# A change to a kernel

A Trainium2 kernel in raw Bass. Each change is traced through the code before it is run; then its result is given, and at the end why.

## The inputs

From the reference program:

~~~python
D_MODEL = 1024
BATCH = 1
SEQ = 256
DEPTH = 1
SB_HEADS = 8
SB_HEAD_DIM = 64
SB_WIDTH = SB_HEADS * SB_HEAD_DIM
SB_BLOCK = 128
POOL_WINDOWS = (2, 4, 8, 16)
POOL_GROUPS = 4
POOL_GROUP_DIM = 64
POOL_WIDTH = POOL_GROUPS * POOL_GROUP_DIM
GM_GROUPS = 4
GM_GROUP_DIM = 64
GM_WIDTH = GM_GROUPS * GM_GROUP_DIM
GM_CHUNK = 128
N_BRANCH = 3
D_FF = 4 * D_MODEL
RMS_EPS = 1e-6
IN_SIZES = (SB_WIDTH, SB_WIDTH, SB_WIDTH, POOL_WIDTH, GM_WIDTH, GM_WIDTH, N_BRANCH * D_MODEL)
D_IN = sum(IN_SIZES)
IN_SPLITS = tuple(int(s) for s in np.cumsum(IN_SIZES)[:-1])
DEPTH_2 = 2
N_MIXERS = 2
N_CONV_LAYERS = (DEPTH_2 + 1) // 2
N_ATTN_LAYERS = DEPTH_2 // 2
N_HEADS = 16
HEAD_DIM = D_MODEL // N_HEADS
MOBA_BLOCK = 256
MOBA_TOP_K = 3
Q_CHUNK = 64
CONV_WIDTH = 31
D_FF_2 = 4 * D_MODEL
N_MOD = 6
EPS = 1e-6
_drawn_inputs = setup_inputs
def setup_inputs(seed=0):
    out = dict(first_inputs(seed))
    for name, value in second_inputs(seed + 1).items():
        if name != "x":
            out[name + "_2"] = value
    return out
def setup_inputs(seed=0):
    import zlib
    import numpy as np
    out = dict(_drawn_inputs(seed))
    spreads = {}
    factors = {'gm_gain': 4.664,
     'b_spatial': 3.01,
     'mix_norm_g_2': 3.805,
     'conv_b_in_2': 8.0,
     'conv_dw_b_2': 8.0,
     'conv_ln_g_2': 4.692,
     'conv_ln_b_2': 8.0,
     'conv_b_out_2': 8.0,
     'attn_q_norm_g_2': 8.0,
     'attn_k_norm_g_2': 8.0}
    for name, (base, spread) in spreads.items():
        noise = np.random.default_rng([zlib.crc32(name.encode()), seed]).standard_normal(out[name].shape)
        drawn = base * np.exp(spread * noise) if base else spread * noise
        out[name] = __import__('jax').numpy.asarray(drawn.astype(out[name].dtype))
    for name, factor in factors.items():
        out[name] = (out[name] * factor).astype(out[name].dtype)
    return out
~~~

## The kernel

This version passes the check below. Parts that the changes do not touch are left out, as marked.

~~~python
from contextlib import ExitStack
import numpy as np
import concourse.bass as bass
from concourse import mybir
ALU = mybir.AluOpType
ACT = mybir.ActivationFunctionType
AX = mybir.AxisListType
F32 = mybir.dt.float32
F32R = mybir.dt.float32r
I32 = mybir.dt.int32
P = 128
SEQ = 256
TT = SEQ // P
D = 1024
KT = D // P
UNIT = 2048
RING = 4
EPS = 1e-6
# ... lines 19 to 22 left out
SB_HEADS = 8
AT_HEADS = 16
TAPS = 31
PAD = TAPS - 1
# ... lines 27 to 32 left out
U_OUT = 25
U_MLP = (29, 73, 121)
# ... lines 35 to 41 stand in the diff
                  ("conv_dw_b", 8), ("conv_ln_g", 8), ("conv_ln_b", 8), ("pool_scale", 2), ("c", 8)):
    PARAMS[_name] = (_at, _n)
# ... lines 44 to 51 stand in the diff
    c[:, C_ID:C_ID + P] = np.eye(P)
    c[:, C_ONE:C_ONE + P] = 1.0
    c[:, C_TRI:C_TRI + P] = i[:, None] > i[None, :]
    c[:, C_M01:C_M01 + P] = i[:, None] < i[None, :]
    c[:, C_KEEP:C_KEEP + P] = i[:, None] <= i[None, :]
    c[:, C_NEG:C_NEG + P] = np.where(i[:, None] < i[None, :], 0.0, NEG)
# ... lines 58 to 64 stand in the diff
        inv[HD * (g % 2):HD * (g % 2) + HD, g // 2] = 1.0 / np.minimum(t, float(w))
    return c, inv.reshape(P, 2 * SEQ)
def build_kernel(nc, x, w_in, w_pool, pool_scale, gm_gain, w_spatial, b_spatial, w_br_sb, w_br_pool,
# ... lines 68 to 73 left out
    with ctx:
# ... lines 75 to 81 left out
        def area(name, n):
            start = size[0]
            size[0] += n
            def at(tile, offset, shape, dt=F32):
                assert offset + nbytes(shape) <= n, (name, tile)
                return nc.alloc_sbuf_tensor_at(tile, shape, dt, offset=start + offset)
            return at
# ... lines 89 to 91 left out
        X = place("X", [P, TT, D])
        hTh = place("hTh", [P, KT, SEQ], F32R)
        hTl = place("hTl", [P, KT, SEQ], F32R)
        hid_area = area("hid", 16384)
        cst = place("cst", [P, C_END])
        pcol = place("pcol", [P, N_PCOL])
        modT = place("modT", [P, 96])
        cond = place("cond", [P, 16])
        stat = place("stat", [P, 352])
        zero_r = place("zero_r", [P, P], F32R)
        qk_gain = place("qk_gain", [P, 2])
# ... lines 103 to 109 stand in the diff
        ada_raw = ada_area("ada_raw", 0, [P, 2, 4, 512])
        ada_acc = acc_area("ada_acc", 0, [P, 512])
# ... lines 112 to 115 left out
        diag_n = big("diag_n", 0, [P, TT, P])
        junk_act = big("junk_act", 1024, [P, TT, 2, 512])
        junk_dve = big("junk_dve", 9216, [P, 512])
        y_tmp = big("y_tmp", 12288, [P, D])
# ... lines 120 to 126 stand in the diff
        kT = big("kT", 28672, [P, 4, SEQ])
        gv_sq = big("gv_sq", 16384, [P, SEQ])
# ... lines 129 to 136 left out
        pa = row_area("pa", 4224, [P, 2, 16 + SEQ])
        pb = row_area("pb", 6400, [P, 2, 16 + SEQ])
# ... lines 139 to 150 stand in the diff
        aS = hid_area("aS", 0, [P, 4, 2, 384])
        aT = big("aT", 24576, [P, 2, 2, 384])
        qT2 = ada_area("qT2", 0, [P, KT, SEQ])
        kT2 = ada_area("kT2", 8192, [P, KT, SEQ])
        ps = ctx.enter_context(nc.psum_tensor("ps", [P, 8, 512], F32))
        ident = cst[:, C_ID:C_ID + P]
        ones = cst[:, C_ONE:C_ONE + P]
        tri = cst[:, C_TRI:C_TRI + P]
        m01 = cst[:, C_M01:C_M01 + P]
# ... lines 160 to 165 stand in the diff
        def sem(name):
            return ctx.enter_context(nc.semaphore(name))
# ... lines 168 to 170 left out
        used = sem("used")
        ada_landed = [sem(f"ada_landed{i}") for i in range(2)]
        ada_step = sem("ada_step")
# ... lines 174 to 177 left out
        par_in = [sem("par_in_first"), sem("par_in_rest")]
# ... lines 179 to 184 left out
        dve_chain = sem("dve_chain")
# ... lines 186 to 197 left out
        diag_ok = sem("diag_ok")
# ... lines 199 to 202 left out
        hT_lo = sem("hT_lo")
# ... lines 204 to 219 left out
        z_done = sem("z_done")
# ... lines 221 to 232 left out
        two_merged = sem("two_merged")
        merged = sem("merged")
# ... lines 235 to 246 stand in the diff
        cs_sig = sem("cs_sig")
        cs_y = sem("cs_y")
# ... lines 249 to 276 left out
        def pool_step(pool, u):
            n, slot = u + RING, u % RING
            pool.wait_ge(hi_made, n + 1)
            pool.wait_ge(lo_made, n)
            nc.gpsimd.tensor_tensor(lo[:, slot], raw[:, slot], hi[:, slot].bitcast(F32),
                                    ALU.subtract).then_inc(lo_made, 1)
        def act_step(act, u, j=None):
            act.wait_ge(used, u + 1)
            if not isinstance(u, int) or u + RING < N_UNITS:
                split_hi(act, u + RING, slot_of(u, j))
        def dve_step(dve, u, j=None, turn=False):
            if not isinstance(u, int) or u + RING < N_UNITS:
                split_lo(dve, u + RING, slot_of(u, j), turn)
        def slot_of(u, j):
            return (u if j is None else j) % RING
        def load(sp, n, src, j=None):
            slot = slot_of(n, j)
            if not isinstance(n, int) or n >= RING:
                sp.wait_ge(lo_made, n - (RING - 1))
            dst = raw[:, slot].rearrange("p (k n) -> p k n", k=src.shape[1])
            sp.dma_start(dst, src).then_inc(raw_landed[slot], 16)
        def rows3(w):
            return w.rearrange("(k p) n -> p k n", p=P)
        def unit_w(pe, u, j, act_h, act_l, k0, bank, first, nk=4, half=None):
# ... lines 301 to 304 left out
            for k4 in range(0, nk, 4):
                if k4 and half is not None:
                    pe.wait_ge(*half)
                for ct in range(UNIT // nk // P):
                    o = ps[:, bank + ct // 2, (ct % 2) * SEQ:(ct % 2 + 1) * SEQ]
                    c = slice(ct * P, (ct + 1) * P)
                    for k in range(k4, k4 + 4):
                        mm(pe, o, wh[:, k, c], act_h[:, k0 + k], first and k == 0 and ct % 2 == 0)
                        mm(pe, o, wh[:, k, c], act_l[:, k0 + k])
                        last = mm(pe, o, wl[:, k, c], act_h[:, k0 + k])
# ... lines 315 to 321 stand in the diff
            wl = lo[:, slot].rearrange("p (k n) -> p k n", k=nk)
            parts = UNIT // nk // cols
            for tt in range(TT):
                t = slice(tt * P, (tt + 1) * P)
                for c in range(parts):
# ... lines 327 to 332 stand in the diff
                if final and tt == 0:
                    last.then_inc(tile0_done, 1)
            last.then_inc(used, 1)
        def transposes(pe, src, ready, diag=None):
# ... lines 337 to 349 left out
        def hT_act(act, fill, b, scale, bias, mod=None):
            if mod is None:
                for k in range(KT):
                    act.wait_ge(tr_done, 4 * fill + k // 2 + 1)
                    nc.scalar.activation(hTh[:, k], tr_bank(k), ACT.Identity, bias=bias(k),
                                         scale=scale(k)).then_inc(hT_hi, 1)
                return
            for f in (0, 2):
                act.wait_ge(tr_done, 4 * fill + f + 1)
                for k in (2 * f, 2 * f + 1):
                    nc.scalar.activation(whole[:, k], tr_bank(k), ACT.Identity, bias=bias(k),
                                         scale=scale(k)).then_inc(whole_act, 1)
# ... lines 362 to 367 left out
        def hT_dve(dve, fill, b, scale, bias, mod=None):
# ... lines 369 to 392 left out
        def link(dve, ins):
            links["dve"] += 1
            ins.then_inc(dve_chain, 1)
            dve.wait_ge(dve_chain, links["dve"])
        def link_act(act, ins):
            links["act"] += 1
            ins.then_inc(act_chain, 1)
            act.wait_ge(act_chain, links["act"])
# ... lines 401 to 404 left out
        def rsqrt(dve, y, ss, v, a, n, ss2=None):
            if ss2 is None:
                link(dve, nc.vector.tensor_scalar(a, ss, 1.0 / n, EPS, ALU.mult, ALU.add))
            else:
                link(dve, nc.vector.scalar_tensor_tensor(out=a, in0=ss, scalar=EPS, in1=ss2, op0=ALU.add,
                                                         op1=ALU.add))
            nc.vector.tensor_scalar(y.bitcast(I32), a.bitcast(I32), 1, None,
                                    ALU.logical_shift_right).then_inc(dve_chain, 1)
            links["dve"] += 1
            link(dve, nc.vector.tensor_scalar(v, a, -0.5, None, ALU.mult))
            link(dve, nc.vector.tensor_scalar(y.bitcast(I32), y.bitcast(I32), -1.0, RSQRT_MAGIC,
                                              ALU.mult, ALU.add))
            for _ in range(3):
                link(dve, nc.vector.tensor_tensor(a, y, y, ALU.mult))
                link(dve, nc.vector.tensor_tensor(a, a, v, ALU.mult))
                link(dve, nc.vector.scalar_tensor_tensor(out=y, in0=a, scalar=1.5, in1=y, op0=ALU.add,
                                                         op1=ALU.mult))
        N_SS, N_Y, N_A, N_V = stat[:, 0:2], stat[:, 8:10], stat[:, 16:18], stat[:, 24:26]
        LN_EXP, SIGMOIDS = "natural_log_exp_and_others", "sigmoid_and_others"
        def halves(t, tt):
            return t[:, tt, 0:512], t[:, tt, 512:D]
        def ss_col(post, c, tt=0, n=1):
            at = 4 * post + 2 * c + tt
            return stat[:, at:at + n]
        def rstd_col(post, tt=0, n=1):
            at = 8 + 2 * post + tt
            return stat[:, at:at + n]
        def rstd(dve, post, tt=0, n=1):
# ... lines 433 to 457 left out
        def norm_act(act, norm, fill, b, free, scale, bias, mod=None, before=None):
# ... lines 459 to 485 left out
        def diagonals_dve(dve):
            i2, y2 = ident.unsqueeze(1).broadcast_to([P, TT, P]), rstd_col(0, 0, TT).unsqueeze(2)
            nc.vector.tensor_tensor(diag_n[:], i2, y2.broadcast_to([P, TT, P]), ALU.mult).then_inc(diag_ok, 1)
# ... lines 489 to 493 left out
        def norm_dve(dve, norm):
            if norm == 0:
                dve.wait_ge(x_in, 16)
            else:
                dve.wait_ge(x_ver, 2 * norm)
            square_last(dve)
            dve.wait_ge(ss_act, 3 * norm + 3)
            rstd_fast(dve, NORM_ROOT[norm], 0, 0, TT)
            diagonals_dve(dve)
        def dve_inc(s, n=1):
            nc.vector.sem_inc(s, n)
        def stay_warm(n, bank=7):
            for _ in range(n):
                nc.tensor.matmul(ps[:, bank, 0:P], ones, ident, start=True, stop=True)
        def norm_pe(pe, norm):
            if norm == 4:
                pe.wait_ge(row_kept, 2)
            stay_warm((16, 34, 36, 14, 14, 14)[norm])
            transposes(pe, lambda tt, k: X[:, tt, k * P:(k + 1) * P],
                       [(diag_ok, norm + 1 + (norm > 2))] * 2, diag_n)
        def y_bank(tt, c):
            return ps[:, 2 * tt + c]
        def y_half(tt, c):
            return halves((y_tmp, sqr)[tt][:].unsqueeze(1), 0)[c]
        def y_ready(eng, which, last, tt, c):
            if c == 0:
                eng.wait_ge(used, last)
            elif tt == 0:
                eng.wait_ge(tile0_done, which + 1)
            else:
                eng.wait_ge(used, last + 1)
        QUARTERS = ((0, 0), (1, 0), (0, 1), (1, 1))
        def post_act(act, which, last):
            nc.scalar.preload_act_table_set(LN_EXP)
            for tt, c in QUARTERS:
# ... lines 529 to 531 left out
                nc.scalar.activation(junk_act[:, tt, c], y_bank(tt, c), ACT.Square,
                                     scale=D ** -0.5, accum_out=ss_col(1, c, tt)).then_inc(ss_post, 1)
# ... lines 534 to 548 left out
        def gated_dve(dve, which, last, row, norm=True):
            for tt, c in QUARTERS:
# ... lines 551 to 553 left out
                ins = nc.vector.tensor_tensor(x, x, y, ALU.add)
# ... lines 555 to 561 left out
        def gate_row(pe, layer, i):
            pe.wait_ge(ada_kept, (10, 18, 18, 24)[2 * layer + i] + 1)
            for k in range(KT):
                m = layer * 48 + (2, 5)[i] * 8 + k
                last = nc.tensor.matmul(ps[:, 6 + k // 4, (k % 4) * P:(k % 4 + 1) * P],
                                        modT[:, m:m + 1].broadcast_to([P, P]), ident,
                                        start=True, stop=True)
            last.then_inc(row_bc, 1)
        def keep_row(act, layer, i):
            act.wait_ge(row_bc, 2 * layer + i + 1)
            nc.scalar.activation((row_a, row_b)[i][:], pair(6).rearrange("p b n -> p (b n)"),
                                 ACT.Copy).then_inc(row_kept, 1)
        def hid(t, c):
            return t[:, 4 * (c % 2):4 * (c % 2) + 4]
        def mlp_pe(pe, m):
            u0 = U_MLP[m]
            pe.wait_ge(hT_lo, 8 * (2, 5, 8)[m] + 4)
            unit_w(pe, u0, None, hTh, hTl, 0, 4, True)
            pe.wait_ge(hT_lo, 8 * (2, 5, 8)[m] + 8)
            unit_w(pe, u0 + 1, None, hTh, hTl, 4, 4, False)
# ... lines 582 to 587 stand in the diff
                unit_w(pe, u, j, hTh, hTl, 0, 4, True)
# ... lines 589 to 639 left out
            def square(chunk, free):
                pool.wait_ge(relu_done, chunk + 1)
                if free:
                    pool.wait_ge(hid_lo, chunk)
                nc.gpsimd.tensor_tensor(sqr[:], relu[:], relu[:], ALU.mult).then_inc(sq_done, 1)
# ... lines 645 to 650 left out
        ADA_TAIL = ((9, 0, 9), (17, 0, 11), (23, 1, 11))
# ... lines 652 to 718 left out
        def mlp_sp(sp, m, w1, w2, ada_free):
            u0 = U_MLP[m]
            v1, v2 = rows3(w1), rows3(w2)
            def first(n, j, c, h):
                load(sp, n, v1[:, 4 * h:4 * h + 4, bass.ds(c * 512, 512)], j)
            def second(n, j, c, h):
                load(sp, n, v2[:, bass.ds(c * 4, 4), h * 512:h * 512 + 512], j)
            for h in range(2):
                first(u0 + h, u0 + h, 0, h)
            for h in range(2):
                first(u0 + 2 + h, u0 + 2 + h, 1, h)
            sp.wait_ge(*ada_free)
            for h in range(2):
                ada_load(sp, ADA_HEAD[m], h)
            for h in range(2):
                second(u0 + 4 + h, u0 + 4 + h, 0, h)
            with nc.sync.Fori(0, 3, 1) as i:
                n, s = 8 * i + (u0 + 6), u0 + 6
                for j in range(8):
                    c = 2 * i + (2, 1, 3, 2)[j // 2]
                    (first, second)[j // 2 % 2](n + j, s + j, c, j % 2)
                    if m < 2 and j % 2 == 0:
                        ada_load(sp, ada_loop(m, i)[j // 4], j // 2 % 2)
            for h in range(2):
                second(u0 + 30 + h, u0 + 30 + h, 7, h)
                ada_load(sp, ADA_TAIL[m], h)
# ... lines 745 to 755 left out
            return mod_shift(layer, vec + 1, k)
# ... lines 757 to 769 stand in the diff
                                           in1=csg[:, k % 2, 0], op0=ALU.add, op1=ALU.mult).then_inc(cs_y, 1)
        def conv_lo(dve, k):
            dve.wait_ge(cs_y, k + 1)
            dve.wait_ge(hT_hi, 32 + k + 1)
            nc.vector.tensor_tensor(hTl[:, k], cxc[:, k], hTh[:, k].bitcast(F32),
                                    ALU.subtract).then_inc(hT_lo, 1)
        def chunk_bank(g):
            return 2 * (g % 2)
# ... lines 778 to 783 left out
        def _(sp):
            sp.dma_start(X[:], x.rearrange("a (t p) d -> p (a t) d", p=P)).then_inc(x_in, 16)
# ... lines 786 to 794 stand in the diff
                sp.dma_start(gm_row[:], row(gm_gain[0])).then_inc(misc_in, 16)
# ... lines 796 to 805 left out
            for c in range(4):
                for h in range(2):
                    load(sp, 2 * c + h, win[:, 4 * h:4 * h + 4, 512 * c:512 * c + 512])
                    if c == 0 and h == 0:
                        sp.wait_ge(par_in[0], 16 * N_PAR_DMAS[0])
# ... lines 811 to 826 left out
            def square(first, w):
                for c in range(2):
# ... lines 829 to 841 stand in the diff
                         rows3(attn_w_qkv_2[0])[:, 4 * h:4 * h + 4, 512 * c:512 * c + 512])
# ... lines 843 to 851 left out
        def _(pe):
            pe.wait_ge(par_in[0], 16 * N_PAR_DMAS[0])
            pe.wait_ge(cst_in, 16)
            nc.tensor.transpose(ps[:, 0, 0:N_MISC], prow[0:N_MISC, 0], ident[0:N_MISC, 0:N_MISC]).then_inc(
                par_tr, 1)
# ... lines 857 to 864 stand in the diff
            for c, bank in ((0, 0), (1, 2)):
                if c == 0:
                    pe.wait_ge(hT_lo, 4)
                unit_w(pe, 2 * c, None, hTh, hTl, 0, bank, True)
                if c == 0:
                    pe.wait_ge(hT_lo, 8)
# ... lines 871 to 881 left out
            unit_x(pe, U_GV, None, hTh, hTl, 0, lambda tt, c: ps[:, 2, tt * SEQ:(tt + 1) * SEQ],
                   True, nk=8, cols=SEQ)
# ... lines 884 to 950 left out
            pe.wait_ge(br_done, 2)
            unit_x(pe, U_BR + 3, None, hidh, hidl, 6, lambda tt, c: ps[:, 2 * c + tt], True, nk=2)
            transposes(pe, lambda tt, k: gate[:, k // 4, tt, (k % 4) * P:(k % 4 + 1) * P],
                       [(merged, 1), (merged, 2)])
            def square(first, b, whole=False):
                for c in range(2):
                    for h in range(2):
                        if c == 0:
# ... lines 959 to 1006 stand in the diff
            def qkv(c, between=lambda: None):
                if c >= 2:
                    pe.wait_ge(qk_kept, c - 1)
                for h in range(2):
                    if c == 0:
                        pe.wait_ge(hT_lo, 48 + 4 * h + 4)
# ... lines 1013 to 1016 left out
            def qk_transposes(src, first):
                pe.wait_ge(qk_n, 1 + first // 4)
                for f in range(4):
                    if first + f >= 2:
                        pe.wait_ge(qk_T, first + f - 1)
# ... lines 1022 to 1080 left out
        def _(act):
# ... lines 1082 to 1150 left out
            for k in range(2):
                nc.scalar.activation(hidh[:, 4 + k], ps[:, 5, k * SEQ:(k + 1) * SEQ], ACT.Copy,
                                     scale=par("pool_scale", k)).then_inc(o_hi, 1)
# ... lines 1154 to 1158 left out
            act.wait_ge(used, U_BR)
# ... lines 1160 to 1165 left out
            post_act(act, 1, U_MLP[0] + 31)
            def mod_norm(norm, fill, b, free, layer, vec):
# ... lines 1168 to 1208 stand in the diff
                    act.wait_ge(cs_y, k)
                    nc.scalar.activation(hTh[:, k - 1], cxc[:, k - 1], ACT.Copy).then_inc(hT_hi, 1)
# ... lines 1211 to 1215 left out
            def keep_qkv(c, between=lambda: None):
# ... lines 1217 to 1220 left out
                if c < 4:
                    if c:
                        act.wait_ge(qk_ss, c)
                    nc.scalar.activation(qsq[:], pair(chunk_bank(c)), ACT.Square).then_inc(qk_sq, 1)
                nc.scalar.activation(dst[:, :, (c % 2) * 512:(c % 2 + 1) * 512], pair(chunk_bank(c)),
                                     ACT.Copy).then_inc(qk_kept, 1)
            def keep_T(dst, i, first):
                for f in range(4):
                    act.wait_ge(qk_tr, first + f + 1)
                    nc.scalar.activation(dst[:, 2 * f:2 * f + 2].rearrange("p k n -> p (k n)"),
                                         ps[:, 6 + f % 2], ACT.Copy,
                                         scale=qk_gain[:, i:i + 1]).then_inc(qk_T, 1)
# ... lines 1233 to 1263 left out
        def _(dve):
            nc.vector.sem_inc(ada_step, 8)
# ... lines 1266 to 1269 left out
            nc.vector.tensor_copy(pcol[:, 0:N_MISC], ps[:, 0, 0:N_MISC]).then_inc(par_ok, 1)
# ... lines 1271 to 1277 left out
            for u in range(8):
                if u in (2, 3, 5, 6):
                    ada_unit(dve, *((0, 0), (0, 1), (), (1, 0), (1, 1))[u - 2])
# ... lines 1281 to 1288 stand in the diff
                if u == 4:
                    ada_keep(dve, ADA_IN[0])
                if u == 3:
                    dve.wait_ge(used, 4)
# ... lines 1293 to 1370 left out
            for c in range(2):
                dve.wait_ge(used, U_BR + c + 1)
# ... lines 1373 to 1376 left out
            dve.wait_ge(used, U_BR + 3)
# ... lines 1378 to 1381 left out
            dve.wait_ge(used, U_BR + 4)
            for c in range(2):
# ... lines 1384 to 1386 left out
                nc.vector.tensor_tensor(gate[:, c], gate[:, c], g, ALU.add).then_inc(merged, 1)
            hT_dve(dve, 1, 1, None, None)
            for u in range(U_BR + 2, U_OUT):
                dve_step(dve, u)
            for u in range(U_OUT, U_OUT + 2):
                dve_step(dve, u)
            dve.wait_ge(row_a_in, 16)
# ... lines 1394 to 1399 stand in the diff
            def mod_scales(layer, vec):
# ... lines 1401 to 1410 left out
            post_dve(dve, 1, U_MLP[0] + 31, row_b)
# ... lines 1412 to 1461 stand in the diff
                if k >= 2:
# ... lines 1463 to 1538 left out
        def _(pool):
# ... lines 1540 to 1546 left out
            src = pp
            for g, w in enumerate(WINDOWS):
# ... lines 1549 to 1554 left out
                src = dst
            nc.gpsimd.tensor_tensor(pp[:, :, 16:], pool_mean[:], pp[:, :, 16:],
                                    ALU.subtract).then_inc(pool_in, 1)
            for c in range(2):
                pool.wait_ge(product_ok, c + 1)
                nc.gpsimd.tensor_tensor(gate[:, c], gate[:, c], gate[:, 2 + c], ALU.add).then_inc(two_merged, 1)
            pool.wait_ge(o_lo, 8)
            pool.dma_start(row_a[:], row(g_mix_post[0])).then_inc(row_a_in, 16)
# ... lines 1563 to 1570 stand in the diff
            link_pool(pool, nc.gpsimd.tensor_tensor(row_c[:], row_c[:], row_a[:], ALU.mult))
# ... lines 1572 to 1605 left out
~~~

## The check

Each version is built for the chip and then run in the instruction-level simulator with its race detector on. The run must end, and the outputs must be finite and agree with the reference within bounds. A version can fail by a data race, a semaphore race, a deadlock, NaN or inf, wrong values, a read of memory that it has not written, or a refusal by the build. The simulator fills memory that was never written with NaN and refuses most reads of bytes that still belong to an earlier tile.

## Change 1, to the kernel above

~~~diff
--- before.py
+++ after.py
@@ -35,7 +35,7 @@
 U_CIN, U_COUT = 61, 69
 U_QKV, U_WO = 105, 117
 N_UNITS = 153
-C_ID, C_ONE, C_TRI, C_M01, C_KEEP, C_NEG, C_DIST, C_END = 0, 128, 256, 384, 512, 640, 768, 1152
+C_ID, C_ONE, C_TRI, C_M01, C_KEEP, C_NEG, C_DIST, C_SEL, C_END = 0, 128, 256, 384, 512, 640, 768, 1152, 1184
 PARAMS = {}
 _at = 0
 for _name, _n in (("g_mix_pre", 8), ("g_ff_pre", 8), ("mix_g", 16), ("mlp_g", 16), ("conv_b_in", 16),
@@ -44,8 +44,14 @@
     _at += _n
 N_MISC = _at
 PARAMS["ada_b"] = (128, 96)
-PARAMS["conv_dw"] = (256, TAPS * KT)
-N_PCOL = 256 + TAPS * KT
+TAP_GROUPS = 8
+CH = 32
+STRIPS = P // CH
+N_CH = D // CH
+PARAMS["conv_dw"] = (256, TAP_GROUPS * N_CH)
+N_PCOL = 256 + TAP_GROUPS * N_CH
+U_COLS = PAD + SEQ + 2
+REP_COLS = 4 * (TAP_GROUPS - 1) + SEQ
 def shape_constants():
     c = np.zeros((P, C_END), np.float32)
     i = np.arange(P)
@@ -58,7 +64,8 @@
     near = np.where(i[None, :] <= i[:, None], i[None, :] - i[:, None], FAR)
     c[:, C_DIST:C_DIST + P] = near
     c[:, C_DIST + P:C_DIST + 2 * P] = i[None, :] - i[:, None] - P
-    c[:, C_DIST + 2 * P:] = near
+    c[:, C_DIST + 2 * P:C_SEL] = near
+    c[:, C_SEL:] = i[:, None] % CH == np.arange(CH)[None, :]
     inv = np.zeros((P, 2, SEQ), np.float32)
     t = np.arange(SEQ) + 1.0
     for g, w in enumerate(WINDOWS):
@@ -103,7 +110,7 @@
         ada_area = area("ada", 16384)
         row_area = area("rows", 12288)
         acc_area = area("acc", 2048)
-        big = area("big", 33792)
+        big = area("big", 33600)
         assert size[0] <= nc.sbuf_usable_end
         hidh = hid_area("hidh", 0, [P, 8, SEQ], F32R)
         hidl = hid_area("hidl", 8192, [P, 8, SEQ], F32R)
@@ -120,7 +127,8 @@
         relu = big("relu", 16384, [P, 4 * SEQ])
         sqr = big("sqr", 20480, [P, 4 * SEQ])
         whole = big("whole", 24576, [P, KT, SEQ])
-        prow = big("prow", 16384, [P, 4, P])
+        prow = big("prow", 16384, [P, 2, P])
+        dwrow = big("dwrow", 24576, [P, 2, P])
         wsrow = big("wsrow", 18432, [P, 4, P])
         gate = big("gate", 0, [P, 6, TT, 512])
         qT = big("qT", 24576, [P, 4, SEQ])
@@ -139,12 +147,17 @@
         gu = row_area("gu", 8576, [P, 2, SEQ])
         bsp = row_area("bsp", 10624, [P, 2, P])
         inv = big("inv", 22528, [P, 2, SEQ])
-        u_pad = big("u_pad", 0, [P, KT, PAD + SEQ])
-        cacc = big("cacc", 9152, [P, KT, SEQ])
-        cxc = big("cxc", 17344, [P, KT, SEQ])
-        csg = big("csg", 25536, [P, 2, 2, SEQ])
-        cmean = big("cmean", 29632, [P, SEQ])
-        dw_diag = ada_area("dw_diag", 0, [P, TAPS, P])
+        u_pad = big("u_pad", 0, [P, 2, 2, U_COLS])
+        taps4 = big("taps4", 4608, [P, 3, 2, STRIPS, REP_COLS])
+        cmean = big("cmean", 32064, [P, SEQ])
+        cacc = hid_area("cacc", 0, [P, KT, SEQ])
+        cxc = hid_area("cxc", 8192, [P, KT, SEQ])
+        cvar = hid_area("cvar", 14336, [P, SEQ])
+        ctmp = hid_area("ctmp", 15360, [P, SEQ])
+        csg = row_area("csg", 4096, [P, 2, 2, SEQ])
+        cshift = acc_area("cshift", 0, [P, SEQ])
+        crstd = acc_area("crstd", 1024, [P, SEQ])
+        dw_sel = ada_area("dw_sel", 0, [P, 2, TAP_GROUPS, 2 * STRIPS, CH])
         Qs = big("Qs", 0, [P, TT, D])
         Ks = big("Ks", 8192, [P, TT, D])
         Vs = big("Vs", 16384, [P, TT, D])
@@ -160,6 +173,7 @@
         keep = cst[:, C_KEEP:C_KEEP + P]
         neg = cst[:, C_NEG:C_NEG + P]
         dist = cst[:, C_DIST:C_DIST + 3 * P]
+        sel = cst[:, C_SEL:C_SEL + CH]
         def par(name, j=0, n=1):
             at = PARAMS[name][0] + j
             return pcol[:, at:at + n]
@@ -235,12 +249,19 @@
         pad_ok = sem("pad_ok")
         glu_sig = sem("glu_sig")
         u_ok = sem("u_ok")
-        conv_tap = sem("conv_tap")
-        diag_made = sem("diag_made")
-        diag_used = sem("diag_used")
+        dw_in = sem("dw_in")
+        dw_tr = sem("dw_tr")
+        dw_ok = sem("dw_ok")
+        taps_landed = [sem(f"taps_landed{i}") for i in range(3)]
+        sel_made = sem("sel_made")
+        conv_pe = sem("conv_pe")
         conv_kept = sem("conv_kept")
+        first_sum = sem("first_sum")
+        first_mean = sem("first_mean")
+        var_ok = sem("var_ok")
+        shift_ok = sem("shift_ok")
+        ln_guess = sem("ln_guess")
         cs_sum = sem("cs_sum")
-        cs_rstd = sem("cs_rstd")
         cs_sq = sem("cs_sq")
         cs_xc = sem("cs_xc")
         cs_ln = sem("cs_ln")
@@ -315,7 +336,7 @@
             last.then_inc(used, 1)
         def mm(pe, o, lhs, rhs, start=False):
             return nc.tensor.matmul(o, lhs, rhs, start=start, stop=False, skip_group_check=True)
-        def unit_x(pe, u, j, act_h, act_l, k0, outs, first, nk=4, cols=512, final=False):
+        def unit_x(pe, u, j, act_h, act_l, k0, outs, first, nk=4, cols=512, final=False, need=None):
             slot = slot_of(u, j)
             pe.wait_ge(lo_made, u + 1)
             wh = hi[:, slot].rearrange("p (k n) -> p k n", k=nk)
@@ -327,6 +348,8 @@
                     o = outs(tt, c)
                     n = slice(c * cols, (c + 1) * cols)
                     for k in range(nk):
+                        if need is not None and tt == 0 and c == 0:
+                            pe.wait_ge(hT_lo, need + k0 + k + 1)
                         mm(pe, o, act_h[:, k0 + k, t], wh[:, k, n], first and k == 0)
                         mm(pe, o, act_l[:, k0 + k, t], wh[:, k, n])
                         last = mm(pe, o, act_h[:, k0 + k, t], wl[:, k, n])
@@ -582,6 +605,8 @@
             for b in range(4):
                 nc.tensor.matmul(ps[:, b, 0:2], zero_r[:], zero_r[:, 0:2], start=True, stop=False,
                                  skip_group_check=True)
+            if m == 0:
+                pe.wait_ge(dw_ok, 1)
             ada_sum(pe, ADA_HEAD[m][0])
             def first(c, u, j, chunk):
                 pe.wait_ge(relu_done, chunk)
@@ -757,13 +782,13 @@
         PAR_SRC = (("g_mix_pre", g_mix_pre), ("g_ff_pre", g_ff_pre), ("mix_g", mix_norm_g_2),
                    ("mlp_g", mlp_norm_g_2), ("conv_b_in", conv_b_in_2), ("conv_dw_b", conv_dw_b_2),
                    ("conv_ln_g", conv_ln_g_2), ("conv_ln_b", conv_ln_b_2), ("pool_scale", pool_scale),
-                   ("c", c_2), ("ada_b", ada_b_2), ("conv_dw", conv_dw_2))
-        N_PAR_DMAS = (len(PAR_SRC) - 2, 4)
+                   ("c", c_2), ("ada_b", ada_b_2))
+        N_PAR_DMAS = (len(PAR_SRC) - 1, 2)
         N_MISC_DMAS = 10
-        CONV_PE = (5, 6, 7)
-        CONV_ROUNDS = ((0, 1), (2, 3), (4,))
-        GLU_AFTER = {(0, 13): 1, (0, 26): 2, (1, 8): 3}
-        PAR_REST = ((0, 96), (96, 124), (220, 124))
+        CHUNKS = 4
+        N_TAP_DMAS = STRIPS * STRIPS
+        def taps_in(c):
+            return taps_landed[c % 3], 16 * N_TAP_DMAS * (c // 3 + 1)
         def conv_silu(dve, k):
             dve.wait_ge(cs_sig, k + 1)
             nc.vector.scalar_tensor_tensor(out=cxc[:, k], in0=cxc[:, k], scalar=par("conv_ln_b", k),
@@ -786,9 +811,6 @@
             sp.dma_start(cst[:], consts).then_inc(cst_in, 16)
             def parameter_loads():
                 sp.dma_start(prow[0:96, 1], ada_b_2.rearrange("a (k p) -> (a k) p", p=P)).then_inc(par_in[1], 16)
-                v = conv_dw_2.rearrange("a t (k p) -> (a t k) p", p=P)
-                for g in range(2):
-                    sp.dma_start(prow[0:124, 2 + g], v[124 * g:124 * g + 124]).then_inc(par_in[1], 16)
                 sp.dma_start(wsrow[:], w_spatial[0].rearrange("g t p -> t g p")).then_inc(par_in[1], 16)
             def misc_loads():
                 sp.dma_start(inv[:], inv_count).then_inc(misc_in, 16)
@@ -829,13 +851,39 @@
                     for h in range(2):
                         load(sp, first + 2 * c + h, rows3(w)[:, 4 * h:4 * h + 4, 512 * c:512 * c + 512])
             square(U_OUT, w_out[0])
+            sp.wait_ge(z_done, SB_HEADS)
+            for q in range(TAP_GROUPS):
+                n = min(4, TAPS - 4 * q)
+                r = CH * (q % 4)
+                sp.dma_start(dwrow[r:r + CH, q // 4, 0:CH * n].rearrange("g (s c) -> g s c", c=CH),
+                             conv_dw_2[0, 4 * q:4 * q + n].rearrange("s (g c) -> g s c", c=CH)).then_inc(dw_in, 16)
             mlp_sp(sp, 0, w_ff_in[0], w_ff_out[0], (o_lo, 8))
+            def cin(c, h):
+                load(sp, U_CIN + 2 * c + h,
+                     rows3(conv_w_in_2[0])[:, :, D * h + SEQ * c:D * h + SEQ * c + SEQ])
+            def cout(c, h):
+                load(sp, U_COUT + 2 * h + c, rows3(conv_w_out_2[0])[:, 4 * h:4 * h + 4, 512 * c:512 * c + 512])
+            def spread(c):
+                sp.wait_ge(u_ok, 2 * c + 2)
+                if c == 3:
+                    sp.wait_ge(conv_pe, 1)
+                for j in range(STRIPS):
+                    for t in range(4):
+                        sp.dma_start(taps4[CH * t:CH * t + CH, c % 3, :, j, :],
+                                     u_pad[CH * j:CH * j + CH, c % 2, :, t:t + REP_COLS]).then_inc(
+                                         taps_landed[c % 3], 16)
             for c in range(4):
                 for h in range(2):
-                    load(sp, U_CIN + 2 * c + h,
-                         rows3(conv_w_in_2[0])[:, :, D * h + SEQ * c:D * h + SEQ * c + SEQ])
-            square(U_COUT, conv_w_out_2[0])
-            mlp_sp(sp, 1, mlp_w1_2[0], mlp_w2_2[0], (diag_used, TAPS * len(CONV_PE)))
+                    cin(c, h)
+            spread(0)
+            for c in range(2):
+                cout(c, 0)
+            spread(1)
+            for c in range(2):
+                cout(c, 1)
+            spread(2)
+            spread(3)
+            mlp_sp(sp, 1, mlp_w1_2[0], mlp_w2_2[0], (conv_pe, CHUNKS))
             for c in range(6):
                 for h in range(2):
                     load(sp, U_QKV + 2 * c + h,
@@ -857,8 +905,7 @@
             norm_pe(pe, 0)
             def other_parameters():
                 pe.wait_ge(par_in[1], 16 * N_PAR_DMAS[1])
-                for g, (at, n) in enumerate(PAR_REST):
-                    nc.tensor.transpose(ps[:, 7, at:at + n], prow[0:n, 1 + g], ident[0:n, 0:n])
+                nc.tensor.transpose(ps[:, 7, 0:96], prow[0:96, 1], ident[0:96, 0:96])
                 for g in range(4):
                     last = nc.tensor.transpose(ps[:, 6, g * P:(g + 1) * P], wsrow[:, g], ident)
                 last.then_inc(par_tr, 1)
@@ -959,48 +1006,66 @@
                             pe.wait_ge(hT_lo, 8 * b + (8 if whole else 4 * h + 4))
                         unit_x(pe, first + 2 * c + h, None, hTh, hTl, 4 * h,
                                lambda tt, _, c=c: y_bank(tt, c), h == 0, final=c == 1 and h == 1)
+            def square_by_rows(first, b):
+                for h in range(2):
+                    for c in range(2):
+                        unit_x(pe, first + 2 * h + c, None, hTh, hTl, 4 * h,
+                               lambda tt, _, c=c: y_bank(tt, c), h == 0, final=c == 1 and h == 1,
+                               need=8 * b if c == 0 else None)
             square(U_OUT, 1)
+            pe.wait_ge(dw_in, 16 * TAP_GROUPS)
+            for g in range(2):
+                last = nc.tensor.transpose(ps[:, 6, g * P:(g + 1) * P], dwrow[:, g], ident)
+            last.then_inc(dw_tr, 1)
             norm_pe(pe, 1)
             mlp_pe(pe, 0)
-            norm_pe(pe, 2)
-            pe.wait_ge(hT_lo, 28)
-            for c in range(4):
+            def conv_in(c):
                 if c >= 2:
                     pe.wait_ge(u_ok, 2 * (c - 1))
                 for h in range(2):
                     unit_w(pe, U_CIN + 2 * c + h, None, hTh, hTl, 0, chunk_bank(c) + h, True, nk=8,
                            half=(hT_lo, 32) if c == h == 0 else None)
-                if c == 0:
-                    gate_row(pe, 0, 0)
+            def conv(c):
+                pe.wait_ge(sel_made, c + 1)
+                pe.wait_ge(*taps_in(c))
+                for kk in range(2):
+                    for q in range(TAP_GROUPS):
+                        for j in range(STRIPS):
+                            last = mm(pe, ps[CH * j:CH * j + CH, 4 + c, kk * SEQ:(kk + 1) * SEQ],
+                                      dw_sel[:, c % 2, q, STRIPS * kk + j],
+                                      taps4[:, c % 3, kk, j, 4 * q:4 * q + SEQ], q == 0)
+                last.then_inc(conv_pe, 1)
+            def moments(c):
+                for k in (2 * c, 2 * c + 1):
+                    pe.wait_ge(cs_xc, k + 1)
+                    mm(pe, ps[:, 4, 0:SEQ], ones, cacc[:, k], k == 0)
+                for k in (2 * c, 2 * c + 1):
+                    pe.wait_ge(cs_sq, k + 1)
+                    last = mm(pe, ps[:, 4, SEQ:2 * SEQ], ones, cxc[:, k])
+                return last
+            norm_pe(pe, 2)
+            pe.wait_ge(hT_lo, 28)
+            conv_in(0)
+            gate_row(pe, 0, 0)
+            conv_in(1)
+            conv_in(2)
+            conv(0)
+            conv_in(3)
+            pe.wait_ge(conv_kept, 2)
+            for k in range(2):
+                last = mm(pe, ps[:, 4, 0:SEQ], ones, cacc[:, k], k == 0)
+            last.then_inc(first_sum, 1)
+            conv(1)
+            pe.wait_ge(first_mean, 1)
+            moments(0)
             pe.wait_ge(row_kept, 1)
-            for i, k in enumerate(CONV_PE):
-                pe.wait_ge(u_ok, k + 1)
-                for t in range(TAPS):
-                    pe.wait_ge(diag_made, TAPS * i + t + 1)
-                    mm(pe, ps[:, 4 + i, 0:SEQ], dw_diag[:, t], u_pad[:, k, t:t + SEQ],
-                       t == 0).then_inc(diag_used, 1)
-            for i, k in enumerate((0, 1, 2, 3, 5, 6, 4, 7)):
-                if k in CONV_PE:
-                    pe.wait_ge(conv_kept, k - 4)
-                elif k == 0:
-                    pe.wait_ge(conv_tap, 4 * TAPS)
-                elif k == 4:
-                    pe.wait_ge(conv_tap, 5 * TAPS + 1)
-                last = mm(pe, ps[:, 7, 0:SEQ], ones, cacc[:, k], i == 0)
-            last.then_inc(cs_sum, 1)
-            for k in range(KT):
-                pe.wait_ge(cs_sq, k + 1)
-                for tt in range(TT):
-                    last = mm(pe, ps[:, 4, tt:tt + 1], cacc[:, k, tt * P:(tt + 1) * P], ones[:, 0:1],
-                              k == 0 and tt == 0)
-            last.then_inc(cs_sum, 1)
-            pe.wait_ge(diag_ok, 3 + 1)
-            for tt in range(TT):
-                last = nc.tensor.matmul(ps[:, 5, tt * P:(tt + 1) * P], ones, diag_n[:, tt], start=True,
-                                        stop=True)
-            last.then_inc(cs_rstd, 1)
+            conv(2)
+            moments(1)
+            conv(3)
+            moments(2)
+            moments(3).then_inc(cs_sum, 1)
             stay_warm(18)
-            square(U_COUT, 4)
+            square_by_rows(U_COUT, 4)
             norm_pe(pe, 3)
             mlp_pe(pe, 1)
             norm_pe(pe, 4)
@@ -1168,41 +1233,42 @@
                 act.wait_ge(mod_ok, norm - 1)
                 norm_act(act, norm, fill, b, free, lambda k: mod_scale(layer, vec, k),
                          lambda k: mod_shift(layer, vec, k), mod=norm - 2)
-            def tap_diagonal(act, i, t):
-                at = t * KT + CONV_PE[i]
-                nc.scalar.activation(dw_diag[:, t], ident, ACT.Copy,
-                                     scale=par("conv_dw", at)).then_inc(diag_made, 1)
             mod_norm(2, 3, 3, U_CIN, 0, 0)
             nc.scalar.preload_act_table_set(SIGMOIDS)
             for c in range(4):
-                for h in range(2):
-                    act_step(act, U_CIN + 2 * c + h)
+                act_step(act, U_CIN + 2 * c)
+                act.wait_ge(used, U_CIN + 2 * c + 2)
                 for i in range(2):
                     if c >= 2:
                         act.wait_ge(u_ok, 2 * (c - 2) + i + 1)
                     nc.scalar.activation(csg[:, c % 2, i], ps[:, chunk_bank(c) + 1, i * SEQ:(i + 1) * SEQ],
                                          ACT.Sigmoid, bias=par("conv_b_in", 8 + 2 * c + i)).then_inc(glu_sig, 1)
+                act_step(act, U_CIN + 2 * c + 1)
                 if c == 0:
                     keep_row(act, 0, 0)
-                    act.wait_ge(ada_step, 8 + 8 * (ADA_TAIL[0][0] + 1))
-                    for t in range(TAPS):
-                        tap_diagonal(act, 0, t)
-            for i in range(len(CONV_PE)):
-                if i + 1 < len(CONV_PE):
-                    for t in range(TAPS):
-                        act.wait_ge(diag_used, TAPS * i + t + 1)
-                        tap_diagonal(act, i + 1, t)
-                act.wait_ge(diag_used, TAPS * (i + 1))
-                k = CONV_PE[i]
-                nc.scalar.activation(cacc[:, k], ps[:, 4 + i, 0:SEQ], ACT.Identity,
-                                     bias=par("conv_dw_b", k)).then_inc(conv_kept, 1)
+                if c == 2:
+                    act.wait_ge(conv_pe, 1)
+                    for k in range(2):
+                        nc.scalar.activation(cacc[:, k], ps[:, 4, k * SEQ:(k + 1) * SEQ], ACT.Identity,
+                                             bias=par("conv_dw_b", k)).then_inc(conv_kept, 1)
+            nc.scalar.preload_act_table_set(LN_EXP)
+            act.wait_ge(first_sum, 1)
+            nc.scalar.activation(cmean[:], ps[:, 4, 0:SEQ], ACT.Copy, scale=1.0 / SEQ).then_inc(first_mean, 1)
             for k in range(KT):
                 act.wait_ge(cs_xc, k + 1)
-                act.wait_ge(cs_sum, 1)
-                nc.scalar.activation(cacc[:, k], cxc[:, k], ACT.Square).then_inc(cs_sq, 1)
+                nc.scalar.activation(cxc[:, k], cacc[:, k], ACT.Square).then_inc(cs_sq, 1)
+            act.wait_ge(cs_sum, 1)
+            nc.scalar.activation(ctmp[:], ps[:, 4, 0:SEQ], ACT.Square, scale=1.0 / D).then_inc(shift_ok, 1)
+            nc.scalar.activation(cshift[:], ps[:, 4, 0:SEQ], ACT.Copy, scale=1.0 / D).then_inc(shift_ok, 1)
+            act.wait_ge(var_ok, 1)
+            link_act(act, nc.scalar.activation(crstd[:], cvar[:], ACT.Ln))
+            nc.scalar.activation(crstd[:], crstd[:], ACT.Exp, scale=-0.5).then_inc(ln_guess, 1)
+            nc.scalar.preload_act_table_set(SIGMOIDS)
             for k in range(KT + 1):
                 if k < KT:
                     act.wait_ge(cs_ln, k + 1)
+                    if k >= 2:
+                        act.wait_ge(cs_y, k - 1)
                     nc.scalar.activation(csg[:, k % 2, 0], cxc[:, k], ACT.Sigmoid,
                                          bias=par("conv_ln_b", k)).then_inc(cs_sig, 1)
                 if k:
@@ -1281,8 +1347,7 @@
                 dve_step(dve, u)
                 if u == 0:
                     dve.wait_ge(par_tr, 2)
-                    for at, n, to in ((0, 96, 128), (96, 248, 256)):
-                        link(dve, nc.vector.tensor_copy(pcol[:, to:to + n], ps[:, 7, at:at + n]))
+                    link(dve, nc.vector.tensor_copy(pcol[:, 128:224], ps[:, 7, 0:96]))
                     k4 = keep.unsqueeze(1).broadcast_to([P, 4, P])
                     nc.vector.tensor_tensor(wsT[:], ps[:, 6].rearrange("p (g n) -> p g n", g=4), k4,
                                             ALU.mult).then_inc(par_ok, 1)
@@ -1394,6 +1459,13 @@
             post_dve(dve, 0, U_OUT + 3, row_a)
             norm_dve(dve, 1)
             hT_dve(dve, 2, 2, lambda k: par("g_ff_pre", k), None)
+            dve.wait_ge(dw_tr, 1)
+            link(dve, nc.vector.tensor_copy(par("conv_dw", 0, TAP_GROUPS * N_CH), ps[:, 6, 0:TAP_GROUPS * N_CH]))
+            at, n = PARAMS["conv_dw"]
+            for r in range(4 * TAP_GROUPS - 1, 4 * TAP_GROUPS):
+                q = CH * (r % 4)
+                link(dve, nc.vector.memset(pcol[q:q + CH, at + n - N_CH:at + n], 0.0))
+            dve_inc(dw_ok)
             late_steps(dve, U_OUT + 3, ADA_HEAD[0])
             mlp_dve(dve, 0)
             dve.wait_ge(row_b_in, 16)
@@ -1412,50 +1484,54 @@
             norm_dve(dve, 2)
             mod_hT(3, 3, 0, 0, U_MLP[0] + 31)
             dve.wait_ge(tr_done, 16)
-            link(dve, nc.vector.memset(u_pad[:, :, 0:PAD], 0.0))
+            link(dve, nc.vector.memset(u_pad[:, :, :, 0:PAD], 0.0))
+            link(dve, nc.vector.memset(u_pad[:, :, :, PAD + SEQ:], 0.0))
             def glu(c):
+                if c >= 2:
+                    dve.wait_ge(*taps_in(c - 2))
                 for i in range(2):
                     dve.wait_ge(glu_sig, 2 * c + i + 1)
                     nc.vector.scalar_tensor_tensor(
-                        out=u_pad[:, 2 * c + i, PAD:], in0=ps[:, chunk_bank(c), i * SEQ:(i + 1) * SEQ],
+                        out=u_pad[:, c % 2, i, PAD:PAD + SEQ],
+                        in0=ps[:, chunk_bank(c), i * SEQ:(i + 1) * SEQ],
                         scalar=par("conv_b_in", 2 * c + i), in1=csg[:, c % 2, i], op0=ALU.add,
                         op1=ALU.mult).then_inc(u_ok, 1)
-            glu(0)
-            taps = 0
-            for n, tiles in enumerate(CONV_ROUNDS):
-                dve.wait_ge(u_ok, tiles[-1] + 1)
-                for t in range(TAPS):
-                    for k in tiles:
-                        odd = len(tiles) == 1 and t % 2
-                        acc = cxc[:, k] if odd else cacc[:, k]
-                        w, src = par("conv_dw", t * KT + k), u_pad[:, k, t:t + SEQ]
-                        if t == 0:
-                            ins = nc.vector.tensor_scalar(acc, src, w, par("conv_dw_b", k), ALU.mult,
-                                                          ALU.add)
-                        elif odd and t == 1:
-                            ins = nc.vector.tensor_scalar(acc, src, w, None, ALU.mult)
-                        else:
-                            dve.wait_ge(conv_tap, taps - 1)
-                            ins = nc.vector.scalar_tensor_tensor(out=acc, in0=src, scalar=w, in1=acc,
-                                                                 op0=ALU.mult, op1=ALU.add)
-                        ins.then_inc(conv_tap, 1)
-                        taps += 1
-                    if (n, t) in GLU_AFTER:
-                        glu(GLU_AFTER[n, t])
-            dve.wait_ge(conv_tap, taps)
-            nc.vector.tensor_tensor(cacc[:, 4], cacc[:, 4], cxc[:, 4], ALU.add).then_inc(conv_tap, 1)
+            for c in range(CHUNKS):
+                dve_step(dve, U_CIN + 2 * c)
+                glu(c)
+                dve_step(dve, U_CIN + 2 * c + 1)
+            dve.wait_ge(first_mean, 1)
+            for k in range(KT):
+                if k < 2:
+                    nc.vector.tensor_tensor(cacc[:, k], cacc[:, k], cmean[:], ALU.subtract).then_inc(cs_xc, 1)
+                else:
+                    dve.wait_ge(conv_pe, k // 2 + 1)
+                    nc.vector.scalar_tensor_tensor(
+                        out=cacc[:, k], in0=ps[:, 4 + k // 2, (k % 2) * SEQ:(k % 2 + 1) * SEQ],
+                        scalar=par("conv_dw_b", k), in1=cmean[:], op0=ALU.add,
+                        op1=ALU.subtract).then_inc(cs_xc, 1)
             dve.wait_ge(cs_sum, 1)
-            link(dve, nc.vector.tensor_scalar(cmean[:], ps[:, 7, 0:SEQ], 1.0 / D, None, ALU.mult))
-            for k in range(KT):
-                nc.vector.tensor_tensor(cxc[:, k], cacc[:, k], cmean[:], ALU.subtract).then_inc(cs_xc, 1)
-            dve.wait_ge(cs_sum, 2)
-            rsqrt(dve, rstd_col(0, 0, TT), ps[:, 4, 0:TT], stat[:, 24:26], stat[:, 16:18], D)
-            diagonals_dve(dve)
-            dve.wait_ge(cs_rstd, 1)
+            link(dve, nc.vector.tensor_scalar(cvar[:], ps[:, 4, SEQ:2 * SEQ], 1.0 / D, EPS, ALU.mult, ALU.add))
+            dve.wait_ge(shift_ok, 1)
+            nc.vector.tensor_tensor(cvar[:], cvar[:], ctmp[:], ALU.subtract).then_inc(var_ok, 1)
+            dve.wait_ge(shift_ok, 2)
+            for k in range(2):
+                nc.vector.tensor_tensor(cacc[:, k], cacc[:, k], cshift[:], ALU.subtract).then_inc(cs_xc, 1)
+            dve.wait_ge(var_ok, 1)
+            dve.wait_ge(ln_guess, 1)
+            link(dve, nc.vector.tensor_tensor(ctmp[:], crstd[:], crstd[:], ALU.mult))
+            link(dve, nc.vector.scalar_tensor_tensor(out=ctmp[:], in0=ctmp[:], scalar=-0.5, in1=cvar[:],
+                                                     op0=ALU.mult, op1=ALU.mult))
+            link(dve, nc.vector.scalar_tensor_tensor(out=crstd[:], in0=ctmp[:], scalar=1.5, in1=crstd[:],
+                                                     op0=ALU.add, op1=ALU.mult))
             for k in range(KT + 2):
                 if k < KT:
-                    nc.vector.scalar_tensor_tensor(out=cxc[:, k], in0=cxc[:, k],
-                                                   scalar=par("conv_ln_g", k), in1=ps[:, 5, 0:SEQ],
+                    if k + 2 < KT:
+                        nc.vector.tensor_tensor(cacc[:, k + 2], cacc[:, k + 2], cshift[:],
+                                                ALU.subtract).then_inc(cs_xc, 1)
+                    dve.wait_ge(cs_xc, KT + k + 1)
+                    nc.vector.scalar_tensor_tensor(out=cxc[:, k], in0=cacc[:, k],
+                                                   scalar=par("conv_ln_g", k), in1=crstd[:],
                                                    op0=ALU.mult, op1=ALU.mult).then_inc(cs_ln, 1)
                 if 1 <= k <= KT:
                     conv_silu(dve, k - 1)
@@ -1563,8 +1639,16 @@
             pool.dma_start(row_b[:], row(g_ff_post[0])).then_inc(row_b_in, 16)
             pool.dma_start(row_c[:], row(conv_b_out_2[0])).then_inc(row_c_in, 16)
             mlp_pool(pool, 0)
-            for u in range(U_CIN, U_CIN + 8):
-                pool_step(pool, u)
+            pool.wait_ge(dw_ok, 1)
+            pool.wait_ge(ada_step, 8 + 8 * (ADA_TAIL[0][0] + 1))
+            dw = par("conv_dw", 0, TAP_GROUPS * N_CH).rearrange("p (q g) -> p q g", q=TAP_GROUPS)
+            s4 = sel.unsqueeze(1).unsqueeze(1).broadcast_to([P, TAP_GROUPS, 2 * STRIPS, CH])
+            for c in range(CHUNKS):
+                if c >= 2:
+                    pool.wait_ge(conv_pe, c - 1)
+                g = slice(2 * STRIPS * c, 2 * STRIPS * (c + 1))
+                w = dw[:, :, g].unsqueeze(3).broadcast_to([P, TAP_GROUPS, 2 * STRIPS, CH])
+                nc.gpsimd.tensor_tensor(dw_sel[:, c % 2], s4, w, ALU.mult).then_inc(sel_made, 1)
             pool.wait_ge(row_kept, 1)
             pool.wait_ge(row_c_in, 16)
             pool.wait_ge(tr_done, 16)
~~~

### Trace

1. Hunks, in order.
- Constants: C_SEL (32 columns), TAP_GROUPS 8, CH 32, N_CH 32; conv_dw becomes 256 columns of pcol.
- Areas: big 33600; prow shrinks; new dwrow, u_pad, taps4, cacc/cxc/cvar/ctmp (hid), csg (rows), cshift/crstd (acc), dw_sel (ada).
- Semaphores: dw_in, dw_tr, dw_ok, taps_landed[3], sel_made, conv_pe, first_sum, first_mean, var_ok, shift_ok, ln_guess added; conv_tap, diag_made, diag_used, cs_rstd removed.
- unit_x gains `need`; mlp_pe waits dw_ok.
- SP: dwrow loads, spread(c), reordered cout loads.
- PE: dw transposes into bank 6, convolution in banks 4 to 7, moments in bank 4, no rstd broadcast, square_by_rows.
- ACT: no tap diagonals; squares, Ln/Exp guess.
- DVE: dw copy, glu per chunk, moments arithmetic, and no `diagonals_dve` in the convolution.
- Pool: dw_sel products replace eight pool_steps.

2. Space. cst grows 128 B, pcol goes from 504 to 512 columns (+32 B), big falls 192 B: net 32 B less. u_pad is 2·2·288·4 = 4608 B. taps4 is 3·2·4·284·4 = 27264, ending at 31872, below cmean at 32064, which ends at 33088. dw_sel is 2·8·8·32·4 = 16384, exactly the ada area. These fit.

3. dwrow. For q=7, n=3, so rows 96:128, group 1, columns 96:128 are not loaded, yet `transpose(..., dwrow[:, g], ident)` reads them. Could this be NaN? The block is at bytes 25472 to 25600, inside qT (24576 to 28672), which the first mixer uses before `sp.wait_ge(z_done, SB_HEADS)`; qT's writers are in left-out lines. Stale finite values land in output partitions 96:128, columns 224:256, and the memset of `pcol[96:128, 480:512]` clears them. This is a possible objection to a read of old bytes, left open. Weight layout: partition 32s+c, column 32q+g, matching `par("conv_dw")` rearranged as (q g).

4. Bank 6 between the transposes and the DVE copy. norm_pe(1) follows on PE; stay_warm writes bank 7. The tr_bank definition is left out, so its banks are not shown. ada_sum is held by dw_ok.

5. Tap replication. Strip offset t=3 reads u_pad columns 3 to 286 inclusive, below 288; both pads (0:30 and 286:288) are memset and linked. conv reads 4q to 4q+256, at most 284. Chunk 0: 16 DMAs, wait 256. Chunk 3 reuses taps_landed[0], wait 512, issued after u_ok 8 and conv_pe 1, so chunk 0's waits are past. glu(2) overwrites u_pad slot 0 only after taps_in(0). Ordered.

6. Ring. dve_step(61) makes unit 65 and dve_step(68) makes 72, replacing Pool's eight. SP loads 69 and 70 after spread(0), then 71 and 72 after spread(1). dve_step(65) needs raw 69, already issued; dve_step(67) needs 71, issued before spread(2). The load of 72 needs lo_made 69, from dve_step(64). PE conv_in(3) waits u_ok 4, met by glu(1). ACT at c=2 waits conv_pe 1, which needs taps 0 and sel_made 1. No cycle here.

7. PSUM groups. conv writes ps[32j:32j+32, 4+c]; start at q==0 for kk=1 clears bits of a finished kk=0 half, without clearing data, as the Trainium skill's PSUM page says. moments restarts bank 4 at k=0 after first_mean; the square half finds its bits clear and overwrites. stay_warm(18) hits bank 7 after moments(3), whose cs_xc 8 wait puts DVE's reads of bank 7 earlier.

8. After cs_sum 1, ACT reads bank 4 columns 0:256 for ctmp and cshift while DVE reads 256:512 for cvar. Nothing orders these reads. The Trainium skill's PSUM page counts read against read in one bank and quadrant as a collision on the chip. Whether the race detector flags two reads is not shown; this is a possible fault.

9. Moments. cs_xc reaches 8, then 10 for the first shifts; the loop adds up to 16 and waits 9 to 16. cvar and ctmp alias cxc[6] and cxc[7] but are written after PE's cs_sum and read before those tiles are rewritten. csg aliases row_b after its post_dve use; keep_row(0,0) writes row_a. square_by_rows finishes column half 0 at unit 71, used U_COUT+3, the same form as the U_OUT wait.

10. Removed block and its counts. The old DVE code called `diagonals_dve(dve)` within the convolution, ending in `.then_inc(diag_ok, 1)`. The PE side had `pe.wait_ge(diag_ok, 3 + 1)`. Both are gone. What else counts diag_ok? `norm_pe` passes `[(diag_ok, norm + 1 + (norm > 2))] * 2`, and no hunk touches it.
   - norm 0: wait 1, norm_dve(0) gives 1.
   - norm 1: wait 2, given 2.
   - norm 2: wait 3, given 3.
   - Before the change the convolution gave 4 and norm_dve(3) gave 5, meeting norm 3's wait of 3+1+1 = 5.
   - Now norm_dve(3) gives only 4, against a wait of 5.

11. Could another increment supply the fifth? The next printed source is norm_dve(4), for the norm after mlp 1. DVE must first complete that MLP, which depends on PE's transposes at norm 3. `hT_act` waits `tr_done, 4 * fill + ...`; those transposes sit behind diag_ok 5. No new line increments diag_ok; `dve_inc(dw_ok)` raises another semaphore. PE waits for DVE's next norm while DVE needs PE's transposes. This closes into a deadlock.

12. Ranking. The diag_ok shortfall is certain on every schedule: norm 3 needs 5 and can receive 4. The unloaded dwrow block and the unordered bank-4 reads come earlier in time but depend on how strict the checks are, so both are only possible. The forecast is that the run stops at norm_pe(3) with PE waiting forever.

Verdict before the run: it deadlocks (chance of passing: 3 in 100).

### Result

The version failed with a data race.

~~~text
PsumBankConflict: PSUM bank conflict (core 0): Activation READ(ps) and the earlier DVE READ(ps) both use PSUM bank 4, partitions 0-31, and nothing orders them: the earlier instruction is DVE instruction #388 and engine Activation is only synchronized with DVE instructions through #387.
Prior Instruction I-7442 : DVE TensorScalarPtr wait:S[cs_sum]>=1 out=[dt.float32@cvar_102_set:[[256, 128], [1, 256]]] in=[dt.float32@ps_set+2304:[[4096, 128], [1, 256]], 0.0009765625, 0.000001] op0=AluOpType.mult reverse0=False op1=AluOpType.add reverse1=False apply_transpose=False is_tensor_scalar_addr=False is_scalar_tensor_tensor=False is_tensor_tensor_scan=False negate_second_output=False  update:S[dve_chain]++1
Current Instruction I-6086 : ACT Activation wait:S[cs_sum]>=1 out=[dt.float32@ctmp_103_set:[[256, 128], [1, 256]]] in=[dt.float32@ps_set+2048:[[4096, 128], [1, 256]], 0, 0.0009765625, 0] func=ActivationFunctionType.Square  update:S[shift_ok]++1
~~~

## Trying a fix

Step 8 found it: I-7442 reads bank 4 into cvar, I-6086 reads it into ctmp, both after cs_sum 1. The cshift read needs ordering too, so DVE waits for shift_ok 2. Steps 10 and 11's diag_ok shortfall lies behind it; norm_pe's count is mended as well.

~~~diff
--- before.py
+++ after.py
@@ -534,5 +534,5 @@
             stay_warm((16, 34, 36, 14, 14, 14)[norm])
             transposes(pe, lambda tt, k: X[:, tt, k * P:(k + 1) * P],
-                       [(diag_ok, norm + 1 + (norm > 2))] * 2, diag_n)
+                       [(diag_ok, norm + 1)] * 2, diag_n)
         def y_bank(tt, c):
             return ps[:, 2 * tt + c]
@@ -1512,8 +1512,7 @@
                         op1=ALU.subtract).then_inc(cs_xc, 1)
             dve.wait_ge(cs_sum, 1)
+            dve.wait_ge(shift_ok, 2)
             link(dve, nc.vector.tensor_scalar(cvar[:], ps[:, 4, SEQ:2 * SEQ], 1.0 / D, EPS, ALU.mult, ALU.add))
-            dve.wait_ge(shift_ok, 1)
             nc.vector.tensor_tensor(cvar[:], cvar[:], ctmp[:], ALU.subtract).then_inc(var_ok, 1)
-            dve.wait_ge(shift_ok, 2)
             for k in range(2):
                 nc.vector.tensor_tensor(cacc[:, k], cacc[:, k], cshift[:], ALU.subtract).then_inc(cs_xc, 1)
~~~

DVE reads bank 4 only after both ACT reads. ACT needs only cs_sum 1 for them and waits for var_ok afterwards, so no cycle arises. With one diag_ok increment per norm_dve, norm 3 waits for 4 and norm 4 for 5, which they receive. The remaining risk is a left-out wait that still counts the removed increment, or a later alias of the hid, rows or acc areas; both seem less likely than a pass. Chance of passing: 82 in 100.

The patched version gave wrong values.

~~~text
output 0 (1, 256, 1024): relative error 8.014e-01 (under 2e-2 is asked for); farthest at (0, 97, 365): -9.66847038269043 for 8.86889934539795
~~~

### A second try, on top of the first

The first faults are gone: the run now ends, and a value fault they hid shows. The message names only the output. PE transposes `dwrow` into bank 6, then runs `norm_pe(pe, 1)`; DVE copies bank 6 into `conv_dw` only after `norm_dve(dve, 1)` and after `hT_dve`, which needs that norm's transposes. `tr_bank` is left out, but likely covers banks 4 to 7: `square(U_OUT, 1)` writes banks 0 and 2 once half of hT_lo has come, while tiles 4 to 7 may be unread. Bank 6 then holds normalised activations when copied. The waits order this, so no race is reported. The repair must copy before the overwrite. Placed before `norm_dve(dve, 1)`, the copy precedes diag_ok 2, for which those transposes already wait.

~~~diff
--- before.py
+++ after.py
@@ -1458,6 +1458,4 @@
             dve.wait_ge(row_a_in, 16)
             post_dve(dve, 0, U_OUT + 3, row_a)
-            norm_dve(dve, 1)
-            hT_dve(dve, 2, 2, lambda k: par("g_ff_pre", k), None)
             dve.wait_ge(dw_tr, 1)
             link(dve, nc.vector.tensor_copy(par("conv_dw", 0, TAP_GROUPS * N_CH), ps[:, 6, 0:TAP_GROUPS * N_CH]))
@@ -1467,4 +1465,6 @@
                 link(dve, nc.vector.memset(pcol[q:q + CH, at + n - N_CH:at + n], 0.0))
             dve_inc(dw_ok)
+            norm_dve(dve, 1)
+            hT_dve(dve, 2, 2, lambda k: par("g_ff_pre", k), None)
             late_steps(dve, U_OUT + 3, ADA_HEAD[0])
             mlp_dve(dve, 0)
~~~

The linked copy and memset finish before `diagonals_dve` raises diag_ok to 2, so the transposes of norm 1 can no longer replace the weights. PE raises dw_tr before it enters that norm, and `stay_warm` writes bank 7, so no cycle or new bank conflict follows. Counts stay as they were. The weight layout, the moments and the Newton step recount correctly; the risk is that the left-out `tr_bank` lies elsewhere. Chance of passing: 84 in 100.

The patched version passed the check.

The pass confirms the last patch: moving the copy alone turned wrong values into agreement. That bank 6 belongs to `tr_bank` was guessed from left-out lines; the pass supports it. The patch cures the fault, not run on a chip. DVE now waits for `dw_tr` before its part of norm 1; PE waited for the `dwrow` loads before that norm already. `norm + 1` was never run alone.

## Why change 1 failed

Two engines' accesses to one bank and quadrant need a completion edge, even read against read in disjoint columns; a common release is none. The rule comes from the Trainium skill's PSUM page, which measured `PSUM_COLLISION`, status 1004 and mostly wrong data for such ScalarE and VectorE reads. On a chip the common release lets the two reads overlap, though this kernel was not run there. Before the change DVE alone read both convolution sums, from banks 7 and 4, and ACT squared `cxc` in SBUF.

The second fault has another rule: a result must be read before its bytes are overwritten, and order alone does not make the value right. A wait that puts the reader after the overwrite satisfies a race detector and still delivers the wrong data. Before the change the tap weights went through bank 7 with the other parameters and were copied out at `u == 0`, long before norm 1.

The trace in hindsight. Step 8 found the exact pair, then left it at "Whether the race detector flags two reads is not shown". The check names a race detector, and the PSUM page counts reads against reads as an error. Together they made this a fault to settle, and the printed waits show no edge.

Step 12 then ranked it "only possible" behind the `diag_ok` stop, though step 12 itself says the reads come earlier. DVE needs the reads' results before `cs_ln`, so they precede norm 3. The detector objects to missing order, whatever the timing.

Steps 10 and 11 count correctly: `diag_ok` gets 4 and norm 3 needs 5. No run reached that stop, because the first try already carried `norm + 1`.

Step 4 held the clue to the second fault. It closed `ada_sum` with `dw_ok`, but left the transposes of `norm_pe(pe, 1)` open although the DVE copy stood after `hT_dve`. Step 3's unloaded block is still transposed in the patched version and did not fail there.

To carry over. When a change lets two engines access one PSUM bank in the same quadrant, whatever the columns and even if both only read, look for a chain of waits from the completion of one access to the start of the other, and rank a missing one above any stop that lies later in the run. When a change parks a result in a bank, check that its reader comes before the next writer of the same bytes: a reader ordered after that writer raises no race and gets wrong values.
